# A change to a kernel

A Trainium2 kernel in raw Bass for eight cores. Each change is traced through the code before it is run; then its result is given, and at the end why.

## The inputs

From the reference program:

~~~python
D_MODEL = 1024
BATCH = 1
SEQ = 1024
DEPTH = 1
CHUNK = 64
CONV_DIM = 512
CONV_GROUPS = 8
CONV_WIDTH = 31
N_HEADS = 8
N_KV_HEADS = 2
HEAD_DIM = 64
GQA = N_HEADS // N_KV_HEADS
Q_DIM = N_HEADS * HEAD_DIM
KV_DIM = N_KV_HEADS * HEAD_DIM
MIX_DIM = CONV_DIM + Q_DIM
IN_DIM = 2 * CONV_DIM + Q_DIM + 2 * KV_DIM
WINDOW = 128
WINDOW_CHUNKS = WINDOW // CHUNK
BAND = WINDOW_CHUNKS * CHUNK
D_FF = 2816
N_SUB = 3
RES_WEIGHTS = (0.5, 1.0, 0.5)
EPS = 1e-6
NEG_INF = -1e30
kernel_name = "hymba_conformer_swa_sink_alibi_macaron"
_drawn_inputs = setup_inputs
def setup_inputs(seed: int = 0) -> dict:
    key = jax.random.key(seed)
    ks = jax.random.split(key, 20)
    f32 = jnp.float32
    def nrm(k, shape, fan_in):
        return jax.random.normal(k, shape, f32) * (fan_in ** -0.5)
    return {
        "x": jax.random.normal(ks[0], (BATCH, SEQ, D_MODEL), f32),
        "c": jax.random.normal(ks[1], (BATCH, D_MODEL), f32),
        "ada_w": nrm(ks[2], (DEPTH, D_MODEL, 3 * N_SUB * D_MODEL), D_MODEL),
        "ada_b": 0.01 * jax.random.normal(ks[3], (DEPTH, 3 * N_SUB * D_MODEL), f32),
        "norm_pre": 1.0 + 0.01 * jax.random.normal(ks[4], (DEPTH, N_SUB, D_MODEL), f32),
        "norm_post": 1.0 + 0.01 * jax.random.normal(ks[5], (DEPTH, N_SUB, D_MODEL), f32),
        "ffn1_w_gate": nrm(ks[6], (DEPTH, D_MODEL, D_FF), D_MODEL),
        "ffn1_w_up": nrm(ks[7], (DEPTH, D_MODEL, D_FF), D_MODEL),
        "ffn1_w_down": nrm(ks[8], (DEPTH, D_FF, D_MODEL), D_FF),
        "ffn2_w_gate": nrm(ks[9], (DEPTH, D_MODEL, D_FF), D_MODEL),
        "ffn2_w_up": nrm(ks[10], (DEPTH, D_MODEL, D_FF), D_MODEL),
        "ffn2_w_down": nrm(ks[11], (DEPTH, D_FF, D_MODEL), D_FF),
        "mix_w_in": nrm(ks[12], (DEPTH, D_MODEL, IN_DIM), D_MODEL),
        "conv_w": nrm(ks[13], (DEPTH, CONV_WIDTH, 1, CONV_DIM), CONV_WIDTH),
        "conv_b": 0.01 * jax.random.normal(ks[14], (DEPTH, CONV_DIM), f32),
        "conv_ln_g": 1.0 + 0.01 * jax.random.normal(ks[15], (DEPTH, CONV_DIM), f32),
        "conv_ln_b": 0.01 * jax.random.normal(ks[16], (DEPTH, CONV_DIM), f32),
        "attn_sinks": jax.random.normal(ks[17], (DEPTH, N_HEADS), f32),
        "mix_w_out": nrm(ks[18], (DEPTH, MIX_DIM, D_MODEL), MIX_DIM),
    }
def setup_inputs(seed=0):
    import zlib
    import numpy as np
    out = dict(_drawn_inputs(seed))
    spreads = {}
    factors = {'ada_b': 4.024,
     'norm_pre': 7.872,
     'norm_post': 8.0,
     'conv_b': 64.0,
     'conv_ln_g': 64.0,
     'conv_ln_b': 64.0,
     'attn_sinks': 8.0}
    for name, (base, spread) in spreads.items():
        noise = np.random.default_rng([zlib.crc32(name.encode()), seed]).standard_normal(out[name].shape)
        drawn = base * np.exp(spread * noise) if base else spread * noise
        out[name] = __import__('jax').numpy.asarray(drawn.astype(out[name].dtype))
    for name, factor in factors.items():
        out[name] = (out[name] * factor).astype(out[name].dtype)
    return out
~~~

## The kernel

This version passes the check below. Parts that the changes do not touch are left out, as marked.

~~~python
import numpy as np
import concourse.bass as bass
import concourse.mybir as mybir
from contextlib import ExitStack
from concourse.bass_utils import run_bass_kernel_spmd
F32, F32R = mybir.dt.float32, mybir.dt.float32r
ALU, ACT, AX = mybir.AluOpType, mybir.ActivationFunctionType, mybir.AxisListType
N_CORES = 8
P = 128
SEQ, D = 1024, 1024
KT = D // P
OWN = SEQ // N_CORES
CH = 64
HALO = CH
FF = 2816
NF = FF // P
NU = FF // (2 * P)
CONV, TAPS = 512, 31
CT = CONV // P
NH, HD = 8, 64
EPS = 1e-6
# ... lines 22 to 27 left out
TOK = (HALO + OWN, HALO + OWN, OWN)
# ... lines 29 to 38 left out
DIAGS = 24
ADA = KT // 2
ROW_MODS = {0: (0, 1, 2, 3), 5: (0, 1, 2, 3), 6: (2, 3), 7: (0, 1, 2, 3), 8: (0, 1, 2, 3)}
PAIR = 2 * P
# ... lines 43 to 85 left out
DVE_ADAS = [b for b in STREAM if b[0] == "ada" and b not in PE_ADAS]
HALVED = (("gu", 0), ("gu", 1))
EARLY = ("g2", 1, 0)
def build_program():
# ... lines 90 to 96 stand in the diff
    dn_d = [ext(f"dn{i}", [NF // 2, P, BLK]) for i in range(2)]
    in_d, out_d = ext("w_in", [NT // 2, P, BLK]), ext("w_out", [KT // 2, P, BLK])
    y_d = ext("y", [OWN, D], "ExternalOutput")
    ctx = ExitStack()
    def sb(name, shape, dt=F32):
        return ctx.enter_context(nc.sbuf_tensor(name, shape, dt))
    def sem(name):
        return ctx.enter_context(nc.semaphore(name))
    with ctx:
        raw = sb("raw", [P, RAW, BLK])
        w_hi, w_lo = sb("w_hi", [P, WS, BLK], F32R), sb("w_lo", [P, WS, BLK], F32R)
        h = sb("h", [P, KT * 2 * TOK[0]], F32R)
        act = sb("act", [P, 2 * 4 * P], F32R)
        x_own, x_halo = sb("x_own_sb", [P, D]), sb("x_halo_sb", [P, D])
# ... lines 111 to 116 stand in the diff
        silu_c = sb("silu_c", [P, D])
        silu_pad, tanh_col = sb("silu_pad", [P, KT, 32]), sb("tanh_col", [P, KT])
        silu_col = silu_pad[:, :, 0]
        mod_rows = silu_c[:, :]
        c_row = gate_b[0:1, :]
        gB, uB = sb("gB", [P, TOK[0]]), sb("uB", [P, TOK[0]])
        gs, us = sb("gs", [P, TOK[0]]), sb("us", [P, TOK[0]])
        th, sg, a_f = sb("th", [P, 2 * P]), sb("sg", [P, 2 * P]), sb("a_f", [P, 2 * P])
# ... lines 125 to 130 stand in the diff
        q_buf = hf_buf[:, 0:512].rearrange("p (c g t) -> p c g t", c=2, g=4)
        v_tok = hf_buf[:, 512:768].rearrange("p (c d) -> p c d", c=2)
        k_buf, v_buf = gB, uB
# ... lines 134 to 140 stand in the diff
        amul, gcol = sb("amul", [P, 3, KT]), sb("gcol", [P, 3, KT])
        ssq, root = sb("ssq", [P, 6, 2]), sb("root", [P, 6, 2])
        var, newt = sb("var", [P, 6, 2]), sb("newt", [P, 6, 2])
        half_ssq, mean0 = sb("half_ssq", [P, 3, 2]), sb("mean0", [P, 3])
        eps_col, loaded = sb("eps_col", [P, 1]), sb("loaded", [P, 8])
        sm = sb("sm", [P, 7, NH])
        maskadd = sb("maskadd", [P, 1])
        MX, NEGM, DIFF, SUMS, ES, DEN, RDEN = range(7)
        pgu = ctx.enter_context(nc.psum_tensor("pgu", [P, 4 * 512], F32))
        py = ctx.enter_context(nc.psum_tensor("py", [P, D], F32))
        ph = ctx.enter_context(nc.psum_tensor("ph", [P, D], F32))
        def bank(n):
            return pgu[:, n * 512:(n + 1) * 512]
        def h_view(s):
            return h[:, 0:KT * 2 * TOK[s]].rearrange("p (k c) -> p k c", k=KT)
        T = TOK[0]
        def act1(f):
            return hf_buf[:, (f % 4) * T:(f % 4 + 1) * T]
# ... lines 159 to 168 left out
        first_row = xn[:, 0:2 * PAIR].rearrange("p (i n) -> p i n", i=2)
        mod_bank = (ph, py, py, ph)
        mod_cols = (ph[:, 768:768 + KT], py[:, 512:512 + KT], py[:, 512:512 + KT], ph[:, 768:768 + KT])
        raw_in = [sem(f"raw_in{i}") for i in range(RAW)]
        c_in, cols_in, x_in, xh_in = sem("c_in"), sem("cols_in"), sem("x_in"), sem("xh_in")
        y_out = sem("y_out")
        const_r, dist_r, iota_r, lnh_r = sem("const_r"), sem("dist_r"), sem("iota_r"), sem("lnh_r")
        c_mm, thc_r, silu_r = sem("c_mm"), sem("thc_r"), sem("silu_r")
        thcol_r, silucol_r = sem("thcol_r"), sem("silucol_r")
# ... lines 178 to 184 stand in the diff
        half_r, mean0_r = sem("half_r"), sem("mean0_r")
        gB_r, uB_r, th_r = sem("gB_r"), sem("uB_r"), sem("th_r")
        g_sum, sg_r, u_sum, a_r = sem("g_sum"), sem("sg_r"), sem("u_sum"), sem("a_r")
# ... lines 188 to 194 stand in the diff
        tapd_r, tapp_r, tap_mm = sem("tapd_r"), sem("tapp_r"), sem("tap_mm")
        conv_v, conv_a = sem("conv_v"), sem("conv_a")
        vt_mm, vt_r = sem("vt_mm"), sem("vt_r")
        s_mm, s_r, mx_r, p_r, pn_r = sem("s_mm"), sem("s_r"), sem("mx_r"), sem("p_r"), sem("pn_r")
        pT_mm, pTa_r, pTv_r, o_mm = sem("pT_mm"), sem("pTa_r"), sem("pTv_r"), sem("o_mm")
        o_hi_r, o_lo_r = sem("o_hi_r"), sem("o_lo_r")
        mean_mm, cen_r, sq_r, var_mm = sem("mean_mm"), sem("cen_r"), sem("sq_r"), sem("var_mm")
        lroot_r, yn_r, lth_r, lf_r, c_hi_r, c_lo_r = sem("lroot_r"), sem("yn_r"), sem("lth_r"), sem("lf_r"), sem("c_hi_r"), sem("c_lo_r")
        out_mm, laf_r = sem("out_mm"), sem("laf_r")
        act_self, dve_self, pool_self = sem("act_self"), sem("dve_self"), sem("pool_self")
# ... lines 205 to 218 left out
        def diag_by(n):
            by = POOL_DIAG[:n + 1]
            return (tapp_r, sum(by)) if by[n] else (tapd_r, n + 1 - sum(by))
# ... lines 222 to 227 stand in the diff
        def t_bank(s, jj):
            if s == 0 and jj >= 2:
                return py[:, (jj - 2) * 512:(jj - 1) * 512]
            return bank(jj if s else jj + 2)
# ... lines 232 to 251 left out
        block = ctx.enter_context(nc.Block())
        @block.sync
        def _(sp):
# ... lines 255 to 261 stand in the diff
                if n >= RAW:
                    old = STREAM[n - RAW]
                    if old[0] == "ada":
                        if old in PE_ADAS:
                            sp.wait_ge(row_mm, PE_ADAS.index(old) + 1)
                        else:
                            sp.wait_ge(ada_used, 2 * (DVE_ADAS.index(old) + 1))
                    elif old[:2] == ("dn", 0):
                        sp.wait_ge(*used(old))
                    else:
                        wait_split(sp, old)
                dst, landed, _ = raw_at(b)
                sp.dma_start(dst, sources[b[0]](b)).then_inc(landed, 16)
            for n in range(2):
                d = slice(n * D // 2, (n + 1) * D // 2)
                sp.wait_ge(x1_r, 3 + n)
                sp.dma_start(y_d[:, d], x_own[:, d]).then_inc(y_out, 16)
            sp.wait_ge(y_out, 32)
        @block.gpsimd
        def _(pool):
            one = Chain(pool, pool_self)
# ... lines 283 to 298 left out
            def tap_diags(first, end):
                for n in range(first, end):
# ... lines 301 to 307 left out
                    nc.gpsimd.tensor_scalar(tapd[:, n % DIAGS, :], ident[:, :], tap_of(n), None, ALU.mult).then_inc(tapp_r, 1)
            tap_diags(0, PE_TAPS)
            pool.wait_ge(yn_r, 1)
            for ct in range(CT):
                last = nc.gpsimd.tensor_scalar(ybuf[:, P * ct:P * (ct + 1)], cacc[:, ct, :], lng_col[:, ct:ct + 1],
                                               lnb_col[:, ct:ct + 1], ALU.mult, ALU.add)
            last.then_inc(laf_r, 1)
        @block.scalar
        def _(a):
            one = Chain(a, act_self)
            act_fn = nc.scalar.activation
            def split_hi(b, first=0, end=BLK):
                src, landed, count = raw_at(b)
                a.wait_ge(landed, count)
# ... lines 322 to 332 stand in the diff
                if n >= 2:
                    a.wait_ge(col_mm, n - 1)
                act_fn(first_row[:, n % 2, :], first_at(n)[0], ACT.Copy).then_inc(row_r, 1)
            def group_rows(g):
# ... lines 337 to 341 left out
                width = PAIR * len(GROUPS[g])
                act_fn(mod_rows[:, 0:width], mod_bank[g][:, 0:width], ACT.Copy).then_inc(grp_r, 1)
            def load_table(fn):
                n = next(loads)
                act_fn(loaded[:, n:n + 1], eps_col[:, :], fn)
            def pre_norm(s):
                if s == 0:
                    a.wait_ge(const_r, 1)
# ... lines 350 to 364 stand in the diff
                n, T = 4 * s + jj, TOK[s]
                a.wait_ge(t_mm, n + 1)
                a.wait_ge(mods_r, mods_at(3 * s + 1, 2 * jj))
                if n >= 2:
                    a.wait_ge(h_lo_r, n - 1)
                for i in range(2):
                    j = 2 * jj + i
                    last = act_fn(hf[:, n % 2, i * T:(i + 1) * T], t_bank(s, jj)[:, i * T:(i + 1) * T], ACT.Identity,
                                  bias=modcol[:, 3 * s, j:j + 1], scale=amul[:, s, j:j + 1])
                one(last)
                act_fn(h_view(s)[:, 2 * jj:2 * jj + 2, 0:T],
                       hf[:, n % 2, 0:2 * T].rearrange("p (i t) -> p i t", i=2), ACT.Copy).then_inc(h_hi_r, 1)
            def ffn1():
                for f in range(NF):
# ... lines 379 to 385 left out
                    act_fn(gB[:, :], G[:, T:2 * T], ACT.Copy).then_inc(gB_r, 1)
# ... lines 387 to 389 left out
                    act_fn(th[:, 0:T], gs[:, :], ACT.Tanh, scale=0.5).then_inc(th_r, 1)
# ... lines 391 to 395 left out
                    act_fn(uB[:, :], up[:, T:2 * T], ACT.Copy).then_inc(uB_r, 1)
# ... lines 397 to 399 left out
            def act2_hi(f):
                a.wait_ge(a2_mm, f + 1)
                if f >= 2:
                    a.wait_ge(down_mm, NF // 2 + f - 2)
                act_fn(act2(f)[:, 0:2 * P], bank(2 + f % 2)[:, 0:2 * P], ACT.Copy).then_inc(act2_hi_r, 1)
            def ffn2():
                for f in range(NU):
# ... lines 407 to 416 left out
                    act_fn(th[:, :], bank(f % 2)[:, 0:2 * P], ACT.Tanh, scale=0.5).then_inc(th2_r, 1)
                    if f == GATE2:
                        gate(2)
                load_table(ACT.Sqrt)
                act2_hi(NU - 1)
            def gate(s):
                a.wait_ge(gb_mm, s + 1)
                if s:
# ... lines 425 to 430 stand in the diff
                    act_fn(sbuf_s[:, d], py[:, d], ACT.Square, accum_out=half_ssq[:, s, n:n + 1]).then_inc(half_r, 1)
                a.wait_ge(half_r, 2 * s + 2)
                a.wait_ge(mean0_r, s + 1)
# ... lines 434 to 447 stand in the diff
            first_copy(2)
            h_hi(0, 1)
            h_hi(0, 2)
# ... lines 451 to 464 left out
            def tile(ti):
# ... lines 466 to 469 left out
                own = HALO if kind == "q" else 0
                act_fn(tB[:, ti % 2, own:], bank(ti % 4)[:, T + own:2 * T], ACT.Copy,
                       scale=float(HD) ** -0.5 if kind == "q" else 1.0).then_inc(tB_r, 1)
                if kind == "b":
# ... lines 474 to 476 left out
                    act_fn(th[:, 0:T], gs[:, :], ACT.Tanh, scale=0.5).then_inc(pth_r, 1)
            def tap_diags(first, end):
                for n in range(first, end):
# ... lines 480 to 485 left out
                    act_fn(tapd[:, n % DIAGS, :], ident[:, :], ACT.Copy,
                           scale=tap_of(n)).then_inc(tapd_r, 1)
            done = 0
            for ti in range(GLU):
# ... lines 490 to 495 left out
                done = min(done + 3, DIAGS)
# ... lines 497 to 508 left out
            act_fn(ybuf[:, 0:512], cacc[:, :, :].rearrange("p c t -> p (c t)"), ACT.Square).then_inc(sq_r, 1)
            tile(GLU + 2)
            a.wait_ge(var_mm, 1)
            act_fn(ln_root[:, :], ph[:, 640:768], ACT.Sqrt, bias=eps_col[:, :], scale=1.0 / CONV).then_inc(lroot_r, 1)
# ... lines 513 to 518 left out
            for ct in range(CT):
                last = act_fn(ybuf[:, 512 + P * ct:512 + P * (ct + 1)], cacc[:, ct, :], ACT.Tanh,
                              bias=lnb_col[:, ct:ct + 1], scale=lng_col[:, ct:ct + 1])
            last.then_inc(lth_r, 1)
            a.wait_ge(vt_mm, 1)
            act_fn(v_tok[:, :, :], ph[:, 256:512].rearrange("p (c d) -> p c d", c=2), ACT.Copy).then_inc(vt_r, 1)
            a.wait_ge(lf_r, 1)
            act_fn(mix_c[:, :, 0:OWN], ybuf[:, 512:1024].rearrange("p (c t) -> p c t", c=CT),
                   ACT.Copy).then_inc(c_hi_r, 1)
            split_hi(("g2", 0, 0))
            for kv in range(2):
                heads = slice(4 * kv, 4 * kv + 4)
                a.wait_ge(mx_r, kv + 1)
                for i in range(4 * kv, 4 * kv + 4):
                    act_fn(s_view[:, i, :], s_view[:, i, :], ACT.Exp, bias=sm[:, NEGM, i:i + 1],
                           accum_out=sm[:, SUMS, i:i + 1])
                act_fn(sm[:, ES, heads], sm[:, DIFF, heads], ACT.Exp).then_inc(p_r, 1)
            load_table(ACT.Sqrt)
            a.wait_ge(pT_mm, 1)
            act_fn(pT[:, 0:512], bank(2), ACT.Copy).then_inc(pTa_r, 1)
            a.wait_ge(o_mm, 1)
            act_fn(mix_a[:, :, 0:OWN].rearrange("p g (c t) -> p c g t", c=2),
                   bank(0).rearrange("p (c g t) -> p c g t", c=2, g=4), ACT.Copy).then_inc(o_hi_r, 1)
# ... lines 542 to 550 left out
        def _(dve):
            one = Chain(dve, dve_self)
            TTo, TS, STT = nc.vector.tensor_tensor, nc.vector.tensor_scalar, nc.vector.scalar_tensor_tensor
            def split_lo(b):
                dve.wait_ge(hi_r, split_at(b))
                hi, lo = split_of(b)
                TTo(lo, raw_at(b)[0], hi.bitcast(F32), ALU.subtract).then_inc(lo_r, 1)
            def split_lo_half(b, half):
                at = slice(half * D, (half + 1) * D)
                dve.wait_ge(hi_r, split_at(b) - 1 + half)
                hi, lo = split_of(b)
                TTo(lo[:, at], raw_at(b)[0][:, at], hi[:, at].bitcast(F32), ALU.subtract).then_inc(lo_r, 1)
            def ada(b, r):
                src, landed, count = raw_at(b)
# ... lines 565 to 568 left out
                STT(half, half, 1.0, silu_c[:, :], ALU.mult, ALU.mult,
                    accum_out=modacc[:, m, j:j + 1]).then_inc(ada_used, 1)
# ... lines 571 to 576 left out
            def modulation(m, first, end, group=None):
                s, part, at = m // 3, m % 3, slice(first, end)
# ... lines 579 to 583 left out
                elif m == 0:
                    dve.wait_ge(col_mm, end // 2)
                    sums = first_at(first // 2)[1]
                else:
                    dve.wait_ge(ada_used, 2 * (DVE_ADAS.index(("ada", ADA * m + (end - 1) // 2)) + 1))
# ... lines 589 to 592 left out
                if part == 1:
                    one(ins)
                    ins = STT(amul[:, s, at], modcol[:, m, at], 1.0, of(NPRE + KT * s),
                              ALU.add, ALU.mult)
                if part == 2:
                    one(ins)
                    ins = STT(gcol[:, s, at], modcol[:, m, at], RES[s], of(NPOST + KT * s), ALU.mult, ALU.mult)
                ins.then_inc(mods_r, 1)
            def gate_diag(s):
                dve.wait_ge(mods_r, mods_at(3 * s + 2))
                for j in range(KT):
                    last = TS(gate_buf[s][:, j * P:(j + 1) * P], ident[:, :], gcol[:, s, j:j + 1], None, ALU.mult)
# ... lines 605 to 614 stand in the diff
                def middle(self):
                    dve.wait_ge(dve_self, self.at)
                    self.at = one.mark(STT(self.t, self.y, self.v, self.y, ALU.mult, ALU.mult))
                def end(self):
                    dve.wait_ge(dve_self, self.at)
                    self.at = one.mark(STT(self.y, self.t, 3.0, self.y, ALU.subtract, ALU.mult))
                def ready(self):
                    dve.wait_ge(dve_self, self.at)
                def all(self):
                    self.middle()
                    self.end()
                    self.ready()
            def first_norms():
                dve.wait_ge(ssq_r, 1)
                own = InverseNorm(r_x, 0, 0)
                dve.wait_ge(ssqh_r, 1)
                halo = InverseNorm(r_x, 0, 1)
# ... lines 632 to 641 stand in the diff
                dve.wait_ge(t_mm, n + 1)
                dve.wait_ge(mods_r, mods_at(3 * s + 1, 2 * jj))
                if n >= 2:
                    dve.wait_ge(h_lo_r, n - 1)
                for i in range(2):
                    j = 2 * jj + i
                    last = TS(hf[:, n % 2, i * T:(i + 1) * T], t_bank(s, jj)[:, i * T:(i + 1) * T],
                              amul[:, s, j:j + 1], modcol[:, 3 * s, j:j + 1], ALU.mult, ALU.add)
                one(last)
                input_at[n] = one.mark(nc.vector.tensor_copy(
                    h_view(s)[:, 2 * jj:2 * jj + 2, 0:T], hf[:, n % 2, 0:2 * T].rearrange("p (i t) -> p i t", i=2)))
            def h_lo(s, jj):
                n, T = 4 * s + jj, TOK[s]
                if INPUT_BY[s][jj] == "V":
                    dve.wait_ge(dve_self, input_at[n])
# ... lines 657 to 659 left out
                TTo(hv[:, :, T:2 * T], hf[:, n % 2, 0:2 * T].rearrange("p (i t) -> p i t", i=2),
                    hv[:, :, 0:T].bitcast(F32), ALU.subtract).then_inc(h_lo_r, 1)
# ... lines 662 to 666 left out
            def ffn1():
                late = []
                for f in range(NF):
# ... lines 670 to 672 left out
                    TTo(gs[:, :], G[:, 0:T], gB[:, :], ALU.add).then_inc(g_sum, 1)
# ... lines 674 to 682 left out
                    STT(sg[:, 0:T], th[:, 0:T], 1.0, gs[:, :], ALU.add, ALU.mult).then_inc(sg_r, 1)
                    dve.wait_ge(uB_r, f + 1)
                    TTo(us[:, :], up[:, 0:T], uB[:, :], ALU.add).then_inc(u_sum, 1)
# ... lines 686 to 689 left out
                    STT(act1(f), us[:, :], 0.5, sg[:, 0:T], ALU.mult, ALU.mult).then_inc(a_r, 1)
                    for b, r in halves[-1:]:
                        ada(b, r)
            def act2_lo(f):
                dve.wait_ge(act2_hi_r, f + 1)
                at = act2(f)
                TTo(at[:, 2 * P:4 * P], bank(2 + f % 2)[:, 0:2 * P], at[:, 0:2 * P].bitcast(F32),
                    ALU.subtract).then_inc(act2_lo_r, 1)
            def ffn2():
                for f in range(NU):
# ... lines 700 to 709 left out
                    STT(sg[:, :], th[:, :], 1.0, gate_up[:, 0:2 * P], ALU.add, ALU.mult).then_inc(sg2_r, 1)
# ... lines 711 to 713 left out
                    STT(a_f[:, :], sg[:, :], 0.5, gate_up[:, 2 * P:4 * P], ALU.mult, ALU.mult).then_inc(a2_r, 1)
                act2_lo(NU - 1)
            def residual(s):
                dve.wait_ge(gb_r, s + 1)
                for n in range(2):
                    d = slice(n * 512, (n + 1) * 512)
                    dve.wait_ge(half_r, 2 * s + n + 1)
                    if n == 0:
                        TS(mean0[:, s:s + 1], half_ssq[:, s, 0:1], 1.0 / D, EPS, ALU.mult, ALU.add).then_inc(mean0_r, 1)
                    at = one.mark(TTo(xn[:, d], py[:, d], gate_b[:, d], ALU.mult))
                dve.wait_ge(mean0_r, s + 1)
                dve.wait_ge(ssq_r, 2 * s + 2)
                InverseNorm(r_y, 2 * s + 1, 0, halves=s).all()
                dve.wait_ge(dve_self, at)
                parts = 2 if s == 2 else 1
                for n in range(parts):
                    d = slice(n * D // parts, (n + 1) * D // parts)
# ... lines 731 to 761 stand in the diff
                TS(cols[:, LNG:LNG + CT], cols[:, LNG:LNG + CT], -0.25, None, ALU.mult)
                TS(cols[:, LNB:LNB + CT], cols[:, LNB:LNB + CT], 0.5, None, ALU.mult).then_inc(lnh_r, 1)
# ... lines 764 to 770 stand in the diff
                nc.vector.tensor_copy(dist[:, 0, HALO:P], dist[:, 1, HALO:P]).then_inc(dist_r, 1)
            dve.wait_ge(thcol_r, 1)
            dve.wait_ge(const_r, 1)
            STT(silu_col[:, :], tanh_col[:, :], 1.0, cols[:, CCOL:CCOL + KT], ALU.add, ALU.mult).then_inc(silucol_r, 1)
            constants()
            dve.wait_ge(thc_r, 1)
            STT(silu_c[:, :], ybuf[:, :], 1.0, pgu[:, 0:D], ALU.add, ALU.mult).then_inc(silu_r, 1)
            dve.wait_ge(silu_r, 1)
# ... lines 779 to 796 left out
            h_lo(0, 3)
            for half in range(2):
                split_lo_half(HALVED[1], half)
# ... lines 800 to 806 stand in the diff
            dve.wait_ge(lnh_r, 1)
            dve.wait_ge(dist_r, 1)
            chain = [0, 0]
            def conv_tap(ct, tap):
                src = u_buf[:, ct, HALO - TAPS + 1 + tap:HALO - TAPS + 1 + tap + OWN]
# ... lines 812 to 819 left out
                else:
                    dve.wait_ge(dve_self, chain[tap % 2])
                    ins = STT(to, src, wt, to, ALU.mult, ALU.add)
                chain[tap % 2] = one.mark(ins)
                if tap == TAPS - 1:
                    dve.wait_ge(dve_self, one.n)
                    TTo(cacc[:, ct, :], cacc[:, ct, :], codd[:, :], ALU.add).then_inc(conv_v, 1)
            def tile(ti):
# ... lines 828 to 831 left out
                if kind == "b":
                    TTo(gs[:, :], b[:, 0:T], lo, ALU.add).then_inc(tile_r, 1)
                elif kind == "a":
                    TTo(us[:, :], b[:, 0:T], lo, ALU.add).then_inc(tile_r, 1)
# ... lines 836 to 838 left out
                    TS(u_buf[:, j, 0:HALO], u_buf[:, j, 0:HALO], valid, None, ALU.mult).then_inc(u_r, 1)
                elif kind in "kv":
                    TTo((k_buf if kind == "k" else v_buf)[:, :], b[:, 0:T], lo, ALU.add).then_inc(tile_r, 1)
                else:
                    own = slice(HALO, T)
                    STT(q_buf[:, :, j, :], b[:, own].rearrange("p (c t) -> p c t", c=2), float(HD) ** -0.5,
                        lo[:, own].rearrange("p (c t) -> p c t", c=2), ALU.mult, ALU.add).then_inc(tile_r, 1)
            taps = [(ct, tap) for ct in CONV_DVE for tap in range(TAPS)]
            done = 0
# ... lines 848 to 885 left out
            dve.wait_ge(gb_mm, 2)
            nc.vector.tensor_copy(gate_b[:, :], py[:, :]).then_inc(gb_r, 1)
# ... lines 888 to 890 left out
            STT(ybuf[:, 512:1024], ybuf[:, 512:1024], 1.0, ybuf[:, 0:512], ALU.add, ALU.mult).then_inc(lf_r, 1)
# ... lines 892 to 901 left out
            TTo(mix_c[:, :, OWN:2 * OWN], ybuf[:, 512:1024].rearrange("p (c t) -> p c t", c=CT),
                mix_c[:, :, 0:OWN].bitcast(F32), ALU.subtract).then_inc(c_lo_r, 1)
            for kv in range(2):
# ... lines 905 to 908 left out
                dve.wait_ge(dve_self, scores_at)
# ... lines 910 to 912 left out
                TTo(sm[:, DIFF, heads], sink, mx, ALU.subtract).then_inc(mx_r, 1)
# ... lines 914 to 923 left out
            nc.vector.tensor_copy(pT[:, 512:1024], bank(3)).then_inc(pTv_r, 1)
# ... lines 925 to 937 left out
        def _(pe):
            mm = nc.tensor.matmul
            def transposes(s):
                T = TOK[s]
# ... lines 942 to 958 stand in the diff
                    pe.wait_ge(landed, count)
                    for k in tiles:
                        last = mm(ph[0:1, i * PAIR:(i + 1) * PAIR], silu_col[:, k:k + 1], src[:, k * PAIR:(k + 1) * PAIR],
                                  start=k == 0, stop=k == KT - 1)
                    if k == KT - 1:
                        last.then_inc(row_mm, 1)
            def group_mm(g, blocks):
# ... lines 966 to 972 stand in the diff
                    last.then_inc(row_mm, 1)
# ... lines 974 to 980 stand in the diff
                pe.wait_ge(landed, count)
                if n >= 2:
                    pe.wait_ge(mods_r, mods_at(1, 2 * (n - 2)))
                for k in range(KT):
                    q = slice(32 * (k % 4), 32 * (k % 4) + 32)
                    last = mm(first_at(n)[0][q, :], silu_pad[:, k, :], src[:, k * PAIR:(k + 1) * PAIR],
# ... lines 987 to 994 left out
            def first_unit(n, *chunks):
                hi, lo = split_of(("gu", 0))
                pe.wait_ge(silu_r, 1)
                pe.wait_ge(lo_r, n + 1)
                for jj in chunks:
                    pe.wait_ge(h_lo_r, jj + 1)
                    last = project(bank(n), 0, hi[:, n * D:(n + 1) * D], lo[:, n * D:(n + 1) * D],
                                   range(2 * jj, 2 * jj + 2))
# ... lines 1003 to 1008 stand in the diff
                first_cols(0)
                first_cols(1)
                first_rows(2)
# ... lines 1012 to 1018 left out
            def project(dst, s, whi, wlo, tiles=range(KT), own=False):
                hv = h_view(s)
                for k in tiles:
                    w = slice(k * P, (k + 1) * P)
                    at, h_k, h_hi = dst[:, 0:2 * T], hv[:, k, :], hv[:, k, 0:T]
                    to = dst[:, 0:T]
                    if own:
                        at, h_k = (x.rearrange("p (c t) -> p c t", c=2)[:, :, HALO:T] for x in (at, h_k))
# ... lines 1027 to 1049 left out
            def rows_out(tiles, first, stop, done=None):
# ... lines 1051 to 1058 left out
                if not stop:
                    last.then_inc(done, 1)
            def halves(b):
                return [[x[:, r * D:(r + 1) * D] for x in split_of(b)] for r in range(2)]
            def dn_half(f):
                src, landed, count = raw_at(("dn", 0, f // 2))
                pe.wait_ge(landed, count)
                return src[:, (f % 2) * D:(f % 2 + 1) * D]
            def own_rows(f):
                w = dn_half(f)
                pe.wait_ge(a_r, f + 1)
                for n in range(2):
                    d = slice(n * 512, (n + 1) * 512)
                    last = mm(py[:, d], act1(f)[:, HALO:T], w[:, d], start=f == 0, stop=f == NF - 1)
                    if f == NF - 1:
                        last.then_inc(py_mm, 1)
                if f % 2 and f < NF - 1:
# ... lines 1076 to 1086 stand in the diff
                b = ("dn", 1, f)
                wait_split(pe, b)
                pe.wait_ge(act2_lo_r, f + 1)
                at = act2(f)
                rows_out([(at[:, r * P:(r + 1) * P], at[:, (2 + r) * P:(3 + r) * P], *halves(b)[r]) for r in range(2)],
                         f == 0, f == NU - 1, down_mm)
            def gate(s):
                pe.wait_ge(gdiag_r, s + 1)
                for first in range(0, D, PAIR):
                    d = slice(first, first + PAIR)
                    last = mm((pgu, py, ph)[s][:, d], ones[:, :], gate_buf[s][:, d], start=True, stop=True)
                last.then_inc(gb_mm, 1)
            def ffn1():
                for f in range(1, NF):
# ... lines 1101 to 1103 left out
                            halo_rows(f - 3)
                        own_rows(f - 2)
                own_rows(NF - 2)
                pe.wait_ge(u_sum, NF - 1)
# ... lines 1108 to 1117 stand in the diff
                    pe.wait_ge(act2_lo_r, f - 1)
                for r in range(2):
                    last = nc.tensor.transpose(bank(2 + f % 2)[:, r * P:(r + 1) * P], a_f[:, r * P:(r + 1) * P], ident[:, :])
# ... lines 1121 to 1153 left out
            pe.wait_ge(c_in, 16)
            for n in range(2):
                last = mm(bank(n), ones[0:1, :], c_row[:, n * 512:(n + 1) * 512], start=True, stop=True)
            last.then_inc(c_mm, 1)
# ... lines 1158 to 1166 stand in the diff
                if ti % 2 == 0:
                    wait_split(pe, b)
                if ti >= 4:
                    pe.wait_ge(tile_r, ti - 3)
                hi, lo = (x[:, (ti % 2) * D:(ti % 2 + 1) * D] for x in split_of(b))
                project(bank(ti % 4), 1, hi, lo, own=TILES[ti][0] == "q").then_inc(proj_mm, 1)
# ... lines 1173 to 1244 left out
            for kv in range(2):
                rows = slice(kv * HD, (kv + 1) * HD)
# ... lines 1247 to 1262 left out
            for kv in range(2):
                pe.wait_ge(pTv_r if kv else pTa_r, 1)
                for c in range(2):
                    at = (4 * kv + 2 * c) * P
# ... lines 1267 to 1276 left out
def kernel(x, c, ada_w, ada_b, norm_pre, norm_post, ffn1_w_gate, ffn1_w_up, ffn1_w_down,
# ... lines 1278 to 1280 left out
        return np.asarray(v, dtype=np.float32)
# ... lines 1282 to 1297 left out
    both = np.stack([arr(w)[0].reshape(2, KT // 2, P, NU, 2 * P) for w in (ffn2_w_gate, ffn2_w_up)], axis=4)
# ... lines 1299 to 1305 left out
    for kind, j in TILES:
        at = starts[kind](j)
        order += [np.arange(s, s + P // len(at)) for s in at]
    shared["w_in"] = pairs(feature_tiles(arr(mix_w_in)[0][:, np.concatenate(order)]))
    rows = []
    for kt in range(KT):
        at = [kt * P] if kt < CT else [CONV + (kt - 4) * HD, CONV + kt * HD]
        rows += [np.arange(s, s + P // len(at)) for s in at]
    shared["w_out"] = pairs(arr(mix_w_out)[0][np.concatenate(rows)].reshape(KT, P, D))
    head = np.array([[4 * kv + 2 * g + hh for kv in range(2) for _ in range(2) for g in range(2)] for hh in range(2)])
    sink = arr(attn_sinks)[0][np.repeat(head, CH, axis=0)]
    const = np.concatenate([columns(arr(ada_b)[0]), columns(arr(norm_pre)[0]), columns(arr(norm_post)[0]),
                            columns(arr(conv_w)[0]), columns(conv_b), columns(conv_ln_g), columns(conv_ln_b), sink], axis=1)
    c_cols = columns(arr(c).reshape(D))
    tokens = arr(x)[0]
    maps = []
    for n in range(N_CORES):
# ... lines 1323 to 1329 stand in the diff
    res = run_bass_kernel_spmd(_PROGRAM["nc"], maps, core_ids=list(range(N_CORES)))
    return np.concatenate([r["y"] for r in res.results], axis=0).reshape(np.shape(x))
~~~

## The check

Each version is built for the chip and then run in the instruction-level simulator with its race detector on. The run must end, and the outputs must be finite and agree with the reference within bounds. A version can fail by a data race, a semaphore race, a deadlock, NaN or inf, wrong values, a read of memory that it has not written, or a refusal by the build. The simulator fills memory that was never written with NaN and refuses most reads of bytes that still belong to an earlier tile. The race detector takes semaphore waits and drains, with what follows from them, as order. Queue order serves between TensorE's matmuls and transposes, except in the row-tile case below; on another engine it does not order a compute instruction's write after an earlier compute instruction's read, whatever the distance. It also counts as data races, when nothing orders them, two engines on one PSUM bank and 32-partition quadrant, reads included; two matmuls from different row tiles of one tiling mode into one bank and quadrant; and two Pool instructions in which different Q7 cores both read or both write the same 16 partitions, the cores being counted from each operand's start partition. A wait on an engine's compute instruction covers its earlier compute instructions. Most reads of SBUF or PSUM bytes last written under another tensor's name are refused, padding included.

## Change 1, to the kernel above

~~~diff
--- before.py
+++ after.py
@@ -90,7 +90,7 @@
     nc = bass.Bass("TRN2", target_bir_lowering=False)
     def ext(name, shape, kind="ExternalInput"):
         return nc.dram_tensor(name, shape, F32, kind=kind).ap()
-    x_own_d, x_halo_d = ext("x_own", [OWN, D]), ext("x_halo", [HALO, D])
+    x_own_d, x_halo_d = ext("x_own", [OWN, D]), ext("x_halo", [P, D // 2])
     c_d, cols_d = ext("c_row", [1, D]), ext("cols", [P, NCOLS])
     ada_d = ext("ada", [4 * NM, P, BLK])
     gu_d, g2_d = ext("gu", [NF, P, BLK]), ext("g2", [NU, 2, P, BLK])
@@ -111,6 +111,7 @@
         work = sb("work", [P, 3 * D])
         xn = work[:, 0:D]
         ybuf, sbuf_s = work[:, D:2 * D], work[:, 2 * D:3 * D]
+        gate_h, yh = ybuf[:, 0:D // 2], ybuf[:, D // 2:D]
         tapd = work[:, :].rearrange("p (n k) -> p n k", n=DIAGS)
         gate_b = sb("gate_b", [P, D])
         pT = xn
@@ -125,6 +126,7 @@
         hf_buf = sb("hf_buf", [P, 2 * 2 * TOK[0]])
         hf = hf_buf[:, :].rearrange("p (n t) -> p n t", n=2)
         tB = sb("tB", [P, 2, TOK[0]])
+        xh = x_halo[:, 0:D // 2]
         u_buf = x_halo[:, 0:CT * (HALO + OWN)].rearrange("p (c t) -> p c t", c=CT)
         codd, ln_root = x_halo[:, 768:768 + OWN], x_halo[:, 896:896 + OWN]
         cacc = sb("cacc", [P, CT, OWN])
@@ -134,7 +136,8 @@
         ln_r, ln_var = sb("ln_r", [P, OWN]), sb("ln_var", [P, OWN])
         dist = sb("dist", [P, 2, P])
         slopes = sb("slopes", [P, 4])
-        ident, ones, fold = sb("ident", [P, P]), sb("ones", [P, P]), sb("fold", [P, HALO])
+        ident, ones, fold = sb("ident", [P, P]), sb("ones", [P, P]), sb("fold", [P, P])
+        hats = tB[:, :, 0:P]
         cols = sb("cols_sb", [P, NCOLS])
         modacc, modcol = sb("modacc", [P, NM, KT]), sb("modcol", [P, NM, KT])
         r_x, r_y = sb("r_x", [P, 2]), sb("r_y", [P, 2])
@@ -178,7 +181,7 @@
         row_mm, row_r, col_mm, grp_r = sem("row_mm"), sem("row_r"), sem("col_mm"), sem("grp_r")
         ada_used, mods_r = sem("ada_used"), sem("mods_r")
         hi_r, lo_r = sem("hi_r"), sem("lo_r")
-        ssq_r, ssqh_r, rx_r, xhat_r, xhath_r = sem("ssq_r"), sem("ssqh_r"), sem("rx_r"), sem("xhat_r"), sem("xhath_r")
+        ssq_r, ssqh_r, xhat_r, xhath_r = sem("ssq_r"), sem("ssqh_r"), sem("xhat_r"), sem("xhath_r")
         t_mm, h_hi_r, h_lo_r = sem("t_mm"), sem("h_hi_r"), sem("h_lo_r")
         gate_mm, up_mm, g2_mm, down_mm = sem("gate_mm"), sem("up_mm"), sem("g2_mm"), sem("down_mm")
         halo_mm, py_mm = sem("halo_mm"), sem("py_mm")
@@ -188,7 +191,7 @@
         th2_r, sg2_r, a2_r, a2_mm, act2_hi_r, act2_lo_r = (
             sem("th2_r"), sem("sg2_r"), sem("a2_r"), sem("a2_mm"), sem("act2_hi_r"), sem("act2_lo_r"))
         gdiag_r, gb_mm, gb_r = sem("gdiag_r"), sem("gb_mm"), sem("gb_r")
-        yh_r, fold_mm = sem("yh_r"), sem("fold_mm")
+        hsq_r, hs_mm, gh_r, fold_r = sem("hsq_r"), sem("hs_mm"), sem("gh_r"), sem("fold_r")
         x1_r, x1h_r = sem("x1_r"), sem("x1h_r")
         proj_mm, tB_r, tile_r = sem("proj_mm"), sem("tB_r"), sem("tile_r")
         pth_r, u_r = sem("pth_r"), sem("u_r")
@@ -222,6 +225,10 @@
         def raw_at(b):
             n = AT[b]
             return raw[:, n % RAW, :], raw_in[n % RAW], 16 * (n // RAW + 1)
+        def group_at(g, i):
+            return (i + 2) % 4 if g == 0 else i
+        def halo_sum(n):
+            return bank(2)[:, 508 + n:509 + n]
         def first_at(n):
             at = 512 * (n % 2)
             return ph[:, at:at + PAIR], ph[:, at + PAIR:at + PAIR + 2]
@@ -255,7 +262,7 @@
             sp.dma_start(c_row[:, :], c_d).then_inc(c_in, 16)
             sp.dma_start(cols[:, :], cols_d).then_inc(cols_in, 16)
             sp.dma_start(x_own[:, :], x_own_d).then_inc(x_in, 16)
-            sp.dma_start(x_halo[0:HALO, :], x_halo_d).then_inc(xh_in, 16)
+            sp.dma_start(xh, x_halo_d).then_inc(xh_in, 16)
             sources = {"ada": lambda b: ada_d[b[1]], "gu": lambda b: gu_d[b[1]], "g2": lambda b: g2_d[b[1], b[2]],
                        "dn": lambda b: dn_d[b[1]][b[2]], "in": lambda b: in_d[b[1]], "out": lambda b: out_d[b[1]]}
             for n, b in enumerate(STREAM):
@@ -322,11 +329,14 @@
                 if WN[b] >= WS:
                     a.wait_ge(*used(WEIGHTS[WN[b] - WS]))
                 act_fn(split_of(b)[0][:, first:end], src[:, first:end], ACT.Copy).then_inc(hi_r, 1)
-            def sum_sq(n, src, col, rows, done):
-                total = ssq[0:rows, n, col:col + 1]
-                one(act_fn(sbuf_s[0:rows, :], src, ACT.Square, accum_out=total))
-                act_fn(root[0:rows, n, col:col + 1], total, ACT.Sqrt, bias=eps_col[0:rows, :],
-                       scale=1.0 / D).then_inc(done, 1)
+            def sum_sq(n):
+                one(act_fn(sbuf_s[:, :], x_own[:, :], ACT.Square, accum_out=ssq[:, n, 0:1]))
+                act_fn(root[:, n, 0:1], ssq[:, n, 0:1], ACT.Sqrt, bias=eps_col[:, :], scale=1.0 / D).then_inc(ssq_r, 1)
+            def halo_sq(n, src):
+                act_fn(act[:, 0:D // 2], src, ACT.Square, accum_out=ssq[:, n, 1:2]).then_inc(hsq_r, 1)
+            def halo_root(n):
+                a.wait_ge(hs_mm, n + 1)
+                act_fn(root[:, n, 1:2], halo_sum(n), ACT.Sqrt, bias=eps_col[:, :], scale=1.0 / D).then_inc(ssqh_r, 1)
             loads = iter(range(8))
             def first_copy(n):
                 a.wait_ge(row_mm, n + 1)
@@ -350,15 +360,12 @@
                     a.wait_ge(x_in, 16)
                 else:
                     a.wait_ge(x1_r, s)
-                sum_sq(2 * s, x_own[:, :], 0, P, ssq_r)
+                sum_sq(2 * s)
                 if s < 2:
                     a.wait_ge(*((x1h_r, 1) if s else (xh_in, 16)))
-                    sum_sq(2 * s, x_halo[0:HALO, :], 1, HALO, ssqh_r)
+                    halo_sq(2 * s, xh)
+                    halo_root(2 * s)
                 load_table(ACT.Tanh)
-            def first_hats():
-                a.wait_ge(rx_r, 1)
-                act_fn(ybuf[:, :], x_own[:, :], ACT.Copy, scale=r_x[:, 0:1]).then_inc(xhat_r, 1)
-                act_fn(sbuf_s[0:HALO, :], x_halo[0:HALO, :], ACT.Copy, scale=r_x[0:HALO, 1:2]).then_inc(xhath_r, 1)
             def h_hi(s, jj):
                 if INPUT_BY[s][jj] == "V":
                     return
@@ -425,6 +432,13 @@
                     a.wait_ge(x1_r, s)
                 act_fn(gate_b[:, :], (pgu[:, 0:2 * 512], py[:, :], ph[:, :])[s], ACT.Copy).then_inc(gb_r, 1)
             def post_norm(s):
+                if s == 0:
+                    for n in range(2):
+                        at = slice(n * HALO, (n + 1) * HALO)
+                        last = act_fn(gate_h[at, :], pgu[at, n * 512:(n + 1) * 512], ACT.Copy)
+                    last.then_inc(gh_r, 1)
+                    a.wait_ge(halo_mm, 1)
+                    halo_sq(1, ph[:, 0:512])
                 for n in range(2):
                     d = slice(n * 512, (n + 1) * 512)
                     a.wait_ge(py_mm, 2 * s + n + 1)
@@ -434,14 +448,12 @@
                 act_fn(root[:, 2 * s + 1, 0:1], half_ssq[:, s, 1:2], ACT.Sqrt, bias=mean0[:, s:s + 1],
                        scale=1.0 / D).then_inc(ssq_r, 1)
                 if s == 0:
-                    a.wait_ge(fold_mm, 2)
-                    sum_sq(1, pgu[0:HALO, 2 * 512:4 * 512], 1, HALO, ssqh_r)
+                    halo_root(1)
             a.wait_ge(cols_in, 16)
             act_fn(tanh_col[:, :], cols[:, CCOL:CCOL + KT], ACT.Tanh, scale=0.5).then_inc(thcol_r, 1)
             a.wait_ge(c_mm, 1)
             act_fn(ybuf[:, :], pgu[:, 0:D], ACT.Tanh, scale=0.5).then_inc(thc_r, 1)
             pre_norm(0)
-            first_hats()
             for n in range(2):
                 first_copy(n)
             h_hi(0, 0)
@@ -605,10 +617,11 @@
                 last.then_inc(gdiag_r, 1)
             class InverseNorm:
                 def __init__(self, dst, n, col, halves=None):
+                    total = halo_sum(n) if col else ssq[:, n, 0:1]
                     at = slice(col, col + 1)
                     self.y, self.v, self.t = dst[:, at], var[:, n, at], newt[:, n, at]
                     if halves is None:
-                        TS(self.v, ssq[:, n, at], 1.0 / D, EPS, ALU.mult, ALU.add)
+                        TS(self.v, total, 1.0 / D, EPS, ALU.mult, ALU.add)
                     else:
                         STT(self.v, half_ssq[:, halves, 1:2], 1.0 / D, mean0[:, halves:halves + 1], ALU.mult, ALU.add)
                     self.at = one.mark(nc.vector.reciprocal(self.y, root[:, n, at]))
@@ -632,10 +645,15 @@
                 own.middle()
                 halo.middle()
                 own.end()
-                dve.wait_ge(dve_self, halo.at)
-                STT(halo.y, halo.t, 3.0, halo.y, ALU.subtract, ALU.mult).then_inc(rx_r, 1)
+                halo.end()
+                own.ready()
+                own_hat()
+                halo.ready()
+                halo_hat()
             def own_hat():
-                TS(ybuf[:, :], x_own[:, :], r_x[:, 0:1], None, ALU.mult).then_inc(xhat_r, 1)
+                TS(hats[:, 0, :], ident[:, :], r_x[:, 0:1], None, ALU.mult).then_inc(xhat_r, 1)
+            def halo_hat():
+                TS(hats[:, 1, :], ident[:, :], r_x[:, 1:2], None, ALU.mult).then_inc(xhath_r, 1)
             input_at = [0] * 12
             def h_full(s, jj):
                 n, T = 4 * s + jj, TOK[s]
@@ -731,31 +749,22 @@
                     STT(x_own[:, d], xn[:, d], r_y[:, 0:1], x_own[:, d], ALU.mult, ALU.add).then_inc(x1_r, 1)
             def second_input():
                 dve.wait_ge(ssqh_r, 2)
-                halo = InverseNorm(r_y, 1, 1)
-                dve.wait_ge(x1_r, 1)
-                TTo(xn[0:HALO, :], pgu[0:HALO, 2 * 512:4 * 512], gate_b[0:HALO, :], ALU.mult)
-                halo.all()
-                STT(x_halo[0:HALO, :], xn[0:HALO, :], r_y[0:HALO, 1:2], x_halo[0:HALO, :], ALU.mult,
-                    ALU.add).then_inc(x1h_r, 1)
+                InverseNorm(r_y, 1, 1).all()
+                STT(xh, yh, r_y[:, 1:2], xh, ALU.mult, ALU.add).then_inc(x1h_r, 1)
                 dve.wait_ge(ssq_r, 3)
                 InverseNorm(r_x, 2, 0).all()
-                dve.wait_ge(fold_mm, 2)
                 own_hat()
                 dve.wait_ge(ssqh_r, 3)
                 InverseNorm(r_x, 2, 1).all()
-                for n in range(2):
-                    d = slice(n * D // 2, (n + 1) * D // 2)
-                    TS(sbuf_s[0:HALO, d], x_halo[0:HALO, d], r_x[0:HALO, 1:2], None, ALU.mult).then_inc(xhath_r, 1)
+                halo_hat()
             def third_input():
                 dve.wait_ge(ssq_r, 5)
                 InverseNorm(r_x, 4, 0).all()
                 own_hat()
-            def halo_copy():
-                dve.wait_ge(halo_mm, 1)
-                dve.wait_ge(gb_mm, 1)
-                for n in range(2):
-                    d = slice(n * 512, (n + 1) * 512)
-                    nc.vector.tensor_copy(ybuf[:, d], ph[:, d]).then_inc(yh_r, 1)
+            def halo_gate():
+                dve.wait_ge(gh_r, 1)
+                dve.wait_ge(hsq_r, 2)
+                TTo(yh, ph[:, 0:512], gate_h, ALU.mult)
             def constants():
                 TS(cols[:, NPRE:NPRE + 6 * KT], cols[:, NPRE:NPRE + 6 * KT], -0.5, None, ALU.mult)
                 TS(cols[:, TAPC:TAPC + TAPS * CT], cols[:, TAPC:TAPC + TAPS * CT], 0.5, None, ALU.mult)
@@ -764,7 +773,8 @@
                 dve.wait_ge(lnh_r, 1)
                 dve.wait_ge(iota_r, 2)
                 dve.wait_ge(const_r, 1)
-                TTo(fold[:, :], ident[:, 0:HALO], ident[:, HALO:P], ALU.add)
+                for n in range(2):
+                    TTo(fold[:, n * HALO:(n + 1) * HALO], ident[:, 0:HALO], ident[:, HALO:P], ALU.add).then_inc(fold_r, 1)
                 TS(maskadd[:, :], valid, 1.0, NEG, ALU.subtract, ALU.mult)
                 one(STT(dist[:, 1, :], dist[:, 1, :], -1.0, dist[:, 1, :], ALU.mult, ALU.max))
                 TS(dist[:, 0, 0:HALO], dist[:, 1, 0:HALO], valid, maskadd[:, 0:1], ALU.mult, ALU.add)
@@ -800,7 +810,7 @@
             ffn1()
             adas(ADA1[NF - 2])
             split_lo(("in", 2))
-            halo_copy()
+            halo_gate()
             residual(0)
             second_input()
             h_input(1)
@@ -942,17 +952,24 @@
                 pe.wait_ge(xhat_r, s + 1)
                 if s == 1:
                     pe.wait_ge(gb_r, 1)
-                    pe.wait_ge(x1h_r, 1)
-                for jj in range(4):
-                    if s < 2:
-                        pe.wait_ge(xhath_r, (1, 2 + jj // 2)[s])
-                    for i in range(2):
-                        d = slice((2 * jj + i) * P, (2 * jj + i + 1) * P)
-                        if s < 2:
-                            nc.tensor.transpose(t_bank(s, jj)[:, i * T:i * T + HALO], sbuf_s[0:HALO, d],
-                                                ident[0:HALO, 0:HALO])
-                        last = nc.tensor.transpose(t_bank(s, jj)[:, (i + 1) * T - OWN:(i + 1) * T], ybuf[:, d], ident[:, :])
-                    last.then_inc(t_mm, 1)
+                    pe.wait_ge(gh_r, 1)
+                for j in range(KT):
+                    at = (j % 2 + 1) * T
+                    last = mm(t_bank(s, j // 2)[:, at - OWN:at], x_own[:, j * P:(j + 1) * P], hats[:, 0, :], start=True, stop=True)
+                    if s == 2 and j % 2:
+                        last.then_inc(t_mm, 1)
+                if s < 2:
+                    pe.wait_ge(xhath_r, s + 1)
+                    for j in range(KT):
+                        rows = slice(j // 4 * HALO, (j // 4 + 1) * HALO)
+                        last = mm(t_bank(s, j // 2)[:, j % 2 * T:j % 2 * T + HALO], xh[rows, j % 4 * P:(j % 4 + 1) * P],
+                                  hats[rows, 1, rows], start=True, stop=True)
+                        if j % 2:
+                            last.then_inc(t_mm, 1)
+            def halo_total(n):
+                pe.wait_ge(fold_r, 2)
+                pe.wait_ge(hsq_r, n + 1)
+                mm(halo_sum(n), fold[:, :], ssq[:, n, 1:2], start=True, stop=True).then_inc(hs_mm, 1)
             def row_part(m, blocks, tiles=range(KT)):
                 for i in blocks:
                     src, landed, count = raw_at(("ada", ADA * m + i))
@@ -966,7 +983,7 @@
                 for i in blocks:
                     src, landed, count = raw_at(GROUPS[g][i])
                     pe.wait_ge(landed, count)
-                    dst = mod_bank[g][:, i * PAIR:(i + 1) * PAIR]
+                    dst = mod_bank[g][:, group_at(g, i) * PAIR:(group_at(g, i) + 1) * PAIR]
                     for k in range(KT):
                         q = slice(32 * (k % 4), 32 * (k % 4) + 32)
                         last = mm(dst[q, :], silu_pad[:, k, :], src[:, k * PAIR:(k + 1) * PAIR], start=k < 4, stop=k >= 4)
@@ -974,7 +991,8 @@
             def group_down(g):
                 pe.wait_ge(grp_r, g + 1)
                 for j in range(2 * len(GROUPS[g])):
-                    last = mm(mod_cols[g][:, j:j + 1], mod_rows[:, j * P:(j + 1) * P], ones[:, 0:1], start=True, stop=True)
+                    at = 2 * group_at(g, j // 2) + j % 2
+                    last = mm(mod_cols[g][:, j:j + 1], mod_rows[:, at * P:(at + 1) * P], ones[:, 0:1], start=True, stop=True)
                 last.then_inc(col_mm, 1)
             def first_rows(n):
                 src, landed, count = raw_at(ADA0[n])
@@ -1003,6 +1021,7 @@
                 if jj == 3:
                     last.then_inc((gate_mm, up_mm)[n], 1)
             def start():
+                halo_total(0)
                 first_rows(0)
                 transposes(0)
                 first_rows(1)
@@ -1076,11 +1095,11 @@
                     last.then_inc(down_mm, 1)
             def halo_rows(f):
                 pe.wait_ge(a_r, f + 2)
-                for n in range(2):
-                    d = slice(n * 512, (n + 1) * 512)
-                    for i in range(2):
-                        last = mm(ph[i * HALO:(i + 1) * HALO, d], act1(f + i)[:, 0:HALO], dn_half(f + i)[:, d],
-                                  start=f == 0, stop=f == NF - 2)
+                for i in range(2):
+                    w = dn_half(f + i)
+                    for n in range(2):
+                        last = mm(ph[n * HALO:(n + 1) * HALO, 0:512], act1(f + i)[:, 0:HALO], w[:, n * 512:(n + 1) * 512],
+                                  start=f + i == 0, stop=f + i == NF - 1)
                 if f == NF - 2:
                     last.then_inc(halo_mm, 1)
             def down2(f):
@@ -1108,10 +1127,6 @@
                 gate(0)
                 halo_rows(NF - 2)
                 own_rows(NF - 1)
-                for n in range(2):
-                    pe.wait_ge(yh_r, n + 1)
-                    mm(pgu[0:HALO, (2 + n) * 512:(3 + n) * 512], fold[:, :], ybuf[:, n * 512:(n + 1) * 512],
-                       start=True, stop=True).then_inc(fold_mm, 1)
             def act_rows(f):
                 pe.wait_ge(a2_r, f + 1)
                 if f >= 2:
@@ -1158,9 +1173,12 @@
             pe.wait_ge(silucol_r, 1)
             start()
             ffn1()
-            group_mm(0, range(4))
-            pe.wait_ge(x1_r, 1)
+            group_mm(0, range(0, 2))
+            halo_total(1)
+            pe.wait_ge(x1h_r, 1)
+            group_mm(0, range(2, 4))
             group_mm(1, range(0, 2))
+            halo_total(2)
             transposes(1)
             def tile(ti):
                 b = ("in", ti // 2)
@@ -1323,7 +1341,7 @@
         halo = tokens[n * OWN - HALO:n * OWN] if n else np.zeros((HALO, D), np.float32)
         there = np.full((P, 1), 1.0 if n else 0.0, np.float32)
         maps.append({**shared, "x_own": np.ascontiguousarray(tokens[n * OWN:(n + 1) * OWN]),
-                     "x_halo": np.ascontiguousarray(halo),
+                     "x_halo": np.ascontiguousarray(np.concatenate([halo[:, :D // 2], halo[:, D // 2:]])),
                      "cols": np.ascontiguousarray(np.concatenate([const, there, c_cols], axis=1))})
     if "nc" not in _PROGRAM:
         _PROGRAM["nc"] = build_program()
~~~

### Trace

1. Hunks in order.
- `x_halo_d` becomes [128, 512]. `gate_h`/`yh` are the two halves of `ybuf`, `xh` is `x_halo[:, 0:512]`, `fold` becomes [P, P], and `hats` is a view of `tB`.
- Semaphores: `rx_r`, `yh_r` and `fold_mm` go; `hsq_r`, `hs_mm`, `gh_r` and `fold_r` come.
- `group_at` permutes the group 0 blocks. `halo_sum(n)` is `bank(2)` column 508+n.
- SP: the halo load covers 128 partitions.
- ACT: `sum_sq` is split into `sum_sq`, `halo_sq` (scratch `act`) and `halo_root`. `first_hats` is removed. `post_norm(0)` adds the `gate_h` copies and the halo square.
- DVE: `InverseNorm` may read `halo_sum`. `own_hat`/`halo_hat` write diagonals. `second_input` is rewritten and `halo_gate` replaces `halo_copy`. `fold` is built in two parts.
- PE: `transposes` become matmuls against `hats`; `halo_total` is new; `group_mm`/`group_down` use `group_at`; `halo_rows` puts D halves on partition halves; the fold matmuls go; the order after `ffn1` changes.
- Host: halo halves are stacked along partitions.

2. Does the layout hold? The host stacks columns 0:512 on rows 0:64 and 512:1024 on rows 64:128. For j=0, `rows` is 0:64 and xh columns are 0:128; j=3 takes 384:512; j=7 takes rows 64:128, columns 384:512, which is feature tile 7. The moving operand `hats[rows, 1, rows]` is a 64x64 diagonal block, so the output is [128, 64], scaled per token. The layout is right.

3. Is the fold sum right? `fold[p, m]` is 1 where p and m agree mod 64, so `halo_total` gives ssq[m mod 64] + ssq[m mod 64 + 64] on all 128 partitions. `fold_r` reaches 2 in `constants()`, and `hsq_r` reaches n+1 at `halo_sq(n)`: 1, 2, 3 for n = 0, 1, 2. `hs_mm` waits in `halo_root` are 1, 2, 3, matching the three PE calls. These counts agree.

4. Do different row tiles meet in one bank? Halo j=0..3 use rows 0:64, j=4..7 rows 64:128. For s=0 the banks are 2, 3, py0, py1; for s=1 they are 0, 1, 2, 3. j=3 and j=4 fall in different banks, so no bank takes both row tiles within one call.

5. Startup, s=0. PE: `halo_total(0)` into bank 2. ACT: `halo_root(0)` waits `hs_mm` 1, reads bank 2, increments `ssqh_r`. DVE: `dve.wait_ge(ssqh_r, 1)`, then `InverseNorm(r_x, 0, 1)` reads `halo_sum(0)`. Only later does `own_hat()` increment `xhat_r` to 1. PE `transposes(0)` waits `xhat_r` 1 before writing bank 2. Both readers precede that increment, so bank 2 is safe here. `x_own` and `xh` reach PE through ACT's `x_in`/`xh_in` waits and DVE's waits on ACT.

6. Could startup deadlock? PE needs `fold_r` 2, which DVE produces before waiting on `thc_r`, and `hsq_r` 1, which ACT produces before `halo_root`. No cycle appears in the printed lines.

7. `halo_rows`: for each unit i and half n, the output is `ph[n*64:(n+1)*64, 0:512]`, with start at unit 0 and stop at unit 21. The two halves lie in different quadrants, so one start does not clear the other's bits; this is the Trainium skill's zero-region rule on its PSUM page (bank by written quadrants). The accumulation is sound.

8. The end of ffn1. ACT copies `gate_h` from pgu banks 0 and 1, then `halo_sq(1, ph[:, 0:512])` gives `hsq_r` 2. DVE `halo_gate` waits `gh_r` 1 and `hsq_r` 2 before reading ph bank 0, so ACT and DVE do not overlap there. Meanwhile PE's `group_mm(0, range(0, 2))` goes to `group_at` 2 and 3, ph columns 512:1024, bank 1. Blocks 2 and 3 go to bank 0 only after `x1h_r` 1, whose STT follows `halo_gate`. `group_down` reads back at 2*group_at + j%2, consistent with the permutation.

9. `halo_total(1)` into bank 2: PE's earlier `own_rows(NF - 1)` waited `a_r` NF, which covers the readers of the up/gate banks. ACT reads at `hs_mm` 2, DVE at `ssqh_r` 2, and PE waits `x1h_r` before touching bank 2 again. Ordered.

10. Is `halo_sum(2)` guarded the same way? PE runs `halo_total(2)`, a write to bank 2 column 510, then `transposes(1)`. ACT `halo_root(2)` waits `hs_mm` 3 and reads bank 2. DVE then does `dve.wait_ge(ssqh_r, 3)` and `InverseNorm(r_x, 2, 1)`, whose first `TS(self.v, total, ...)` reads bank 2.

`transposes(1)` opens with `xhat_r` 2, `gb_r` 1 and `gh_r` 1. In `second_input`, `own_hat()` (xhat_r to 2) stands before `dve.wait_ge(ssqh_r, 3)`, the reverse of step 5's order. `gb_r` and `gh_r` are increments from the gate copies, earlier still. After them the loop `for j in range(KT)` writes `t_bank(1, j // 2)`, and `bank(jj if s else jj + 2)` gives banks 0, 0, 1, 1, 2, 2, 3, 3. At j=4 and 5 PE writes bank 2 on all 128 partitions, columns 64:192 and 256:384.

11. Does anything else order those two writes after the reads? `xhath_r` 2, which follows the DVE read, is waited only after the whole own loop. `halo_total(2)` waits `hsq_r` 3, which precedes ACT's root. `t_mm` for s=1 is incremented only in the halo loop. So both the ACT read and the DVE read of column 510 are unordered against PE's writes to bank 2. Columns are disjoint, but the Trainium skill's PSUM page says a different address in the same bank and quadrant still collides, and the check counts it.

12. Remaining places. `hats` in `tB`: ACT's first `tB` write follows `proj_mm`, after PE's reads. `third_input` writes it after `ssq_r` 5, which follows ACT's `x1_r` wait and so DVE's earlier reads. `act` as scratch is written by ACT, with `hs_mm` waits between uses. Operands of the new instructions take at most one PSUM tensor each. The full waits before the Pool tap writes and the ACT call order are left out and are not judged.

13. Weighing: arithmetic and counts hold, no deadlock appears, and the fault met is bank 2 in the second input: the reads of `halo_sum(2)` by ACT and DVE against the own-half matmuls j=4, 5. The missing order exists on every schedule, so the race detector should report a data race on a PSUM bank.

Verdict before the run: it fails with a data race (chance of passing: 5 in 100).

### Result

The version failed with a data race.

~~~text
PsumBankConflict: PSUM bank conflict (core 0): Activation READ(pgu) and the earlier PE WRITE(pgu) both use PSUM bank 2, partitions 0-31, and nothing orders them: the earlier instruction is PE instruction #911 and engine Activation is only synchronized with PE instructions through #905.
Prior Instruction I-3187 :  PE Matmult out=[dt.float32@pgu_set+1280:[[2048, 128], [1, 128]]] in=[dt.float32@tB_set:[[384, 128], [1, 128]], dt.float32@x_own_sb_set+640:[[1024, 128], [1, 128]]] start_tensor_calc=True stop_tensor_calc=True tile_size=(128, 128) tile_position=(0, 0) 
Current Instruction I-680 : ACT Activation out=[dt.float32@root_set+5:[[12, 128], [1, 1]]] in=[dt.float32@pgu_set+1534:[[2048, 128], [1, 1]], dt.float32@eps_col_set:[[1, 128], [1, 1]], 0.0009765625, 0] func=ActivationFunctionType.Sqrt  update:S[ssqh_r]++1
~~~

## Trying a fix

Steps 10 and 11 found this fault. PE's `pgu_set+1280` with `x_own_sb_set+640` is the own-half matmul of j=5, in bank 2. ACT's `pgu_set+1534` is `halo_sum(2)`, column 510. Waiting for `xhath_r` 2 before j=4 follows both ACT's and DVE's reads.

~~~diff
--- before.py
+++ after.py
@@ -955,4 +955,6 @@
                     pe.wait_ge(gh_r, 1)
                 for j in range(KT):
+                    if s == 1 and j == 4:
+                        pe.wait_ge(xhath_r, 2)
                     at = (j % 2 + 1) * T
                     last = mm(t_bank(s, j // 2)[:, at - OWN:at], x_own[:, j * P:(j + 1) * P], hats[:, 0, :], start=True, stop=True)
~~~

`halo_hat` raises `xhath_r` to 2 after DVE read `halo_sum(2)`, and DVE had waited for ACT's root through `ssqh_r` 3, so both reads precede j=4. Nothing before that count needs the held matmuls: `halo_total(2)` is already issued, so no deadlock arises. Banks 0 and 1 need no new wait. What remains is a second fault that the first hid, perhaps in left-out waits around `work` or `tB`. Chance of passing: 85 in 100.

The patched version passed the check.

The run confirms that with the `xhath_r` 2 wait before j=4 the check finds nothing more; the patched version was not run on a chip. The patch cures the fault. It gives up the overlap of own tiles j=4 to 7 with the halo norm, and holds them until `halo_hat()` is done, a little past DVE's last read of the sum. Moving `own_hat()` behind the halo norm in `second_input` would also serve, but would hold j=0 to 3 too.

## Why change 1 failed

The deciding rule comes from the check and the Trainium skill's PSUM page: two engines on one bank and quadrant need an order, reads included and even at disjoint columns. Before the change the halo sum stayed in SBUF `ssq`, so its readers touched no bank, and `pe.wait_ge(xhath_r, (1, 2 + jj // 2)[s])` stood before each group of writes. A chip would be harmed if the accesses overlap: the page measures `PSUM_COLLISION`, status 1004 and wrong read data. This kernel was not run there.

The trace in hindsight. Steps 10 and 11 decided it, and they hold. The message shows ACT against j=5; the j=4 write and the DVE read are partners that the code gives and the message does not show.

Step 12 rested on left-out lines for `tB`, whose ACT wait in `tile` is not printed, and for later uses of `act`. The patched version leaves both accesses as they were and passed, which settles them for the checker. It also leaves sum 0 in bank 2, so step 5's finding that it was ordered stands. The trace named no second fault, and the run showed none.

To carry over. When a small PSUM result is added to a bank that a later matmul loop reuses, check that every engine's read of it is ordered before the loop's first write to that bank, for each call separately: here call 0 had that order and call 2 did not.
